# A change to a kernel

A Trainium2 kernel in raw Bass. Each change is traced through the code before it is run; then its result is given, and at the end why.

## The inputs

From the reference program:

~~~python
D_MODEL = 1024
BATCH = 1
SEQ = 256
DEPTH = 2
A_HEADS = 8
A_HEAD_DIM = 64
A_ROT_DIM = A_HEAD_DIM // 4
A_WIDTH = A_HEADS * A_HEAD_DIM
MOBA_BLOCK = 256
MOBA_TOPK = 3
MOBA_Q_CHUNK = 16
B_HEADS = 8
B_NOPE_DIM = 64
B_ROPE_DIM = 32
B_QK_DIM = B_NOPE_DIM + B_ROPE_DIM
B_V_DIM = 64
B_WIDTH = B_HEADS * B_V_DIM
B_Q_RANK = 384
B_KV_RANK = 256
ATTN_Q_BLOCK = 128
ROPE_THETA = 500000.0
N_BRANCH = 2
EPS = 1e-6
NEG = -1e30
D_FF = 2816
N_EXPERTS = 8
EXPERT_TOPK = 2
N_DENSE = (DEPTH + 1) // 2
N_MOE = DEPTH // 2
IN_SPLITS = (A_WIDTH, A_WIDTH, A_WIDTH, B_Q_RANK, B_KV_RANK, B_ROPE_DIM, N_BRANCH * D_MODEL)
IN_WIDTH = sum(IN_SPLITS)
SPLIT_IDX = tuple(int(v) for v in np.cumsum(IN_SPLITS)[:-1])
kernel_name = "hybrid_moba_mla_gated_moe_block"
_drawn_inputs = setup_inputs
def setup_inputs(seed: int = 0) -> dict:
    key = jax.random.key(seed)
    ks = jax.random.split(key, 24)
    f32 = jnp.float32
    def w(k, shape, fan_in):
        return jax.random.normal(k, shape, f32) * (fan_in ** -0.5)
    def g(k, shape):
        return 1.0 + 0.1 * jax.random.normal(k, shape, f32)
    return {
        "x": jax.random.normal(ks[0], (BATCH, SEQ, D_MODEL), f32),
        "attn_norm": g(ks[1], (DEPTH, D_MODEL)),
        "w_in": w(ks[2], (DEPTH, D_MODEL, IN_WIDTH), D_MODEL),
        "moba_q_norm": g(ks[3], (DEPTH, A_HEAD_DIM)),
        "moba_k_norm": g(ks[4], (DEPTH, A_HEAD_DIM)),
        "mla_cq_norm": g(ks[5], (DEPTH, B_Q_RANK)),
        "w_uq": w(ks[6], (DEPTH, B_Q_RANK, B_HEADS * B_QK_DIM), B_Q_RANK),
        "mla_ckv_norm": g(ks[7], (DEPTH, B_KV_RANK)),
        "w_ukv": w(ks[8], (DEPTH, B_KV_RANK, B_HEADS * (B_NOPE_DIM + B_V_DIM)), B_KV_RANK),
        "mla_q_norm": g(ks[9], (DEPTH, B_QK_DIM)),
        "mla_k_norm": g(ks[10], (DEPTH, B_QK_DIM)),
        "w_branch_a": w(ks[11], (DEPTH, A_WIDTH, D_MODEL), A_WIDTH),
        "w_branch_b": w(ks[12], (DEPTH, B_WIDTH, D_MODEL), B_WIDTH),
        "w_out": w(ks[13], (DEPTH, D_MODEL, D_MODEL), D_MODEL),
        "ffn_norm": g(ks[14], (DEPTH, D_MODEL)),
        "dense_w_gate_up": w(ks[15], (N_DENSE, D_MODEL, 2 * D_FF), D_MODEL),
        "dense_w_down": w(ks[16], (N_DENSE, D_FF, D_MODEL), D_FF),
        "router_w": w(ks[17], (N_MOE, D_MODEL, N_EXPERTS), D_MODEL),
        "expert_w_gate_up": w(ks[18], (N_MOE, N_EXPERTS, D_MODEL, 2 * D_FF), D_MODEL),
        "expert_w_down": w(ks[19], (N_MOE, N_EXPERTS, D_FF, D_MODEL), D_FF),
    }
def setup_inputs(seed=0):
    import zlib
    import numpy as np
    out = dict(_drawn_inputs(seed))
    spreads = {}
    factors = {}
    for name, (base, spread) in spreads.items():
        noise = np.random.default_rng([zlib.crc32(name.encode()), seed]).standard_normal(out[name].shape)
        drawn = base * np.exp(spread * noise) if base else spread * noise
        out[name] = __import__('jax').numpy.asarray(drawn.astype(out[name].dtype))
    for name, factor in factors.items():
        out[name] = (out[name] * factor).astype(out[name].dtype)
    return out
~~~

## The kernel

This version passes the check below. Parts that the changes do not touch are left out, as marked.

~~~python
import math
from contextlib import ExitStack
import numpy as np
import concourse.bass as bass
from concourse import mybir
F32 = mybir.dt.float32
F32R = mybir.dt.float32r
I32 = mybir.dt.int32
BF16 = mybir.dt.bfloat16
ALU = mybir.AluOpType
ACT = mybir.ActivationFunctionType
AX_X = mybir.AxisListType.X
P = 128
D = 1024
T = 256
NT = T // P
DT = D // P
DEPTH = 2
# ... lines 19 to 21 left out
HEADS = 8
A_DIM, A_ROT = 64, 16
B_NOPE, B_ROT, B_V = 64, 32, 64
B_DIM = B_NOPE + B_ROT
WIDTH = HEADS * A_DIM
Q_RANK, KV_RANK = 384, 256
LOW = Q_RANK + KV_RANK + B_ROT
OFF_Q, OFF_K, OFF_V, OFF_LOW = 0, WIDTH, 2 * WIDTH, 3 * WIDTH
OFF_GATE = OFF_LOW + LOW
DFF = 2816
NEXP, TOPK = 8, 2
# ... lines 33 to 35 left out
FF_W = (512, 512, 512, 512, 384, 384)
FF_AT = (0, 512, 1024, 1536, 2048, 2432)
# ... lines 38 to 41 left out
RAW = 3
# ... lines 43 to 63 left out
UNITS = mixer_units(0) + dense_units() + mixer_units(1)
# ... lines 65 to 82 left out
        lo, hi = pieces(FF - 1 if p in (4, 5) else (p - 10) // 6)[p % 2]
# ... lines 84 to 89 left out
CONST = {}
# ... lines 91 to 94 left out
    CONST[_name] = (_at, _at + _n)
    _at += _n
NCONST = _at
# ... lines 98 to 105 left out
    halves = lambda a: (np.asarray(a, np.float32).view(np.uint32) >> 16).astype(np.uint16).view(np.float32)
# ... lines 107 to 113 left out
        both = lambda a, b: np.concatenate([a, b], 1).reshape(NT, P, rot).transpose(1, 0, 2).reshape(P, NT * rot)
# ... lines 115 to 122 left out
        self.bank, self.fill, self.free, self.done = bank, fill, free, done
# ... lines 124 to 126 left out
    def use(self, bank, evacs=1, fills=1):
        t = Tile(bank, self.fills[bank] + 1, self.drains[bank], self.drains[bank] + evacs)
        self.fills[bank] += fills
        self.drains[bank] += evacs
        return t
# ... lines 132 to 134 left out
def trunk(nc, a, out, h_rows):
    banks = Banks(8)
    tile = {}
    def plan_mixer(l):
# ... lines 139 to 142 left out
            tile["cq", l, t] = banks.use(4 + 2 * t)
            tile["ckv", l, t] = banks.use(5 + 2 * t)
# ... lines 145 to 147 left out
        for j, evacs in enumerate((2, 1, 2)):
            tile["lowT", l, j] = banks.use(4 + j, evacs)
        for t, b in enumerate((7, 0)):
            tile["v", l, t] = banks.use(b)
        for half in range(2):
            for t in range(NT):
# ... lines 154 to 159 stand in the diff
        for t in range(NT):
            for half in range(2):
                tile["ukv", l, t, half] = banks.use(4 + 2 * t + half, 2)
# ... lines 163 to 167 left out
                tile["gate", l, k // 2] = banks.use(4 + k // 2 % 2)
# ... lines 169 to 181 left out
                tile["wo", l, t, half] = banks.use(t + 2 * half)
# ... lines 183 to 188 left out
            tile["dense", t, half] = banks.use(4 + 2 * t + half, 1, 0)
# ... lines 190 to 203 left out
    for u, (kind, x0, x1, _) in enumerate(UNITS):
# ... lines 205 to 207 left out
    with ExitStack() as ctx:
        def sb(name, shape, dt=F32):
            return ctx.enter_context(nc.sbuf_tensor(name, shape, dt))
        def sem(name):
            return ctx.enter_context(nc.semaphore(name))
# ... lines 213 to 215 left out
        def over(name, shape, at, dt=F32R):
            return nc.alloc_sbuf_tensor_at(name, shape, dt, offset=at)
        ps = [ctx.enter_context(nc.psum_tensor(f"ps{b}", [P, 512], F32)) for b in range(8)]
        x = sb("x_res", [P, NT, D])
        h = sb("h_scaled", [P, NT, D])
# ... lines 221 to 226 left out
        MIX_COLS = 20224
        mix_at, mix = placed("mix", [P, MIX_COLS])
        cst = sb("cst", [P, NCONST])
        gcol = sb("gcol", [P, 2 * (2 * DT + 5)])
        g_heads = sb("g_heads", [P, DEPTH, 2 * A_DIM + 2 * B_DIM])
        router = sb("router", [P, DT, NEXP])
# ... lines 233 to 239 stand in the diff
        ms_x, rs_x = small[:, 0:2], small[:, 2:4]
        ss_low, rs_low = small[:, 4:8], small[:, 8:12]
        neg_max = small[:, 12:16].rearrange("p (b c) -> p b c", b=2)
        row_max = small[:, 16:20].rearrange("p (b c) -> p b c", b=2)
        ss_h = small[:, 20:84].rearrange("p (w c) -> p w c", w=4)
# ... lines 245 to 249 left out
            top[0] += n
            return top[0] - n
# ... lines 252 to 262 stand in the diff
        qk_b = mix[:, o_qkb:o_qkb + 2 * NT * HEADS * B_DIM].rearrange("p (w t c) -> p w t c", w=2, t=NT)
        o_ta = part(4 * 4 * P)
        qkT_a = mix[:, o_ta:o_ta + 4 * 4 * P].rearrange("p (g c) -> p g c", g=4)
        prod = mix[:, o_ta:o_ta + 4 * T].rearrange("p (b c) -> p b c", b=2)
# ... lines 267 to 279 left out
        d_act = mix[:, o:o + NT * 512].rearrange("p (t c) -> p t c", t=NT)
        o = part(NT * 512)
        d_hid = mix[:, o:o + NT * 512].rearrange("p (t c) -> p t c", t=NT)
# ... lines 283 to 316 left out
        raw_in = [sem(f"raw{r}_in") for r in range(RAW)]
        hi_ready = sem("hi_ready")
        split = sem("split")
        used = sem("used")
# ... lines 321 to 327 stand in the diff
        half_set = sem("half_set")
        gcol_turned = sem("gcol_turned")
        gcol_set = sem("gcol_set")
# ... lines 331 to 337 stand in the diff
        low_rstd = sem("low_rstd")
# ... lines 339 to 342 left out
        sq_used = sem("sq_used")
# ... lines 344 to 354 left out
        d_silu = sem("d_silu")
        d_hid_done = sem("d_hid_done")
# ... lines 357 to 364 left out
        e_silu = sem("e_silu")
# ... lines 366 to 386 left out
        items_known = sem("items_known")
# ... lines 388 to 393 stand in the diff
        def view(b, *shape):
            n = math.prod(shape)
            flat = ps[b][:, 0:n]
            return flat if len(shape) == 1 else flat.rearrange("p (a c) -> p a c", a=shape[0])
        def unit_use(u):
# ... lines 399 to 403 left out
            return filled[tile[t_].bank], tile[t_].fill
        G0 = {"attn": 0, "ffn": DT, "cq": 2 * DT, "ckv": 2 * DT + 3}
        GN = {"attn": DT, "ffn": DT, "cq": 3, "ckv": 2}
        GL = 2 * DT + 5
        def gain(l, name, j):
# ... lines 409 to 415 stand in the diff
            def rows(ap):
                return ap.rearrange("(k p) c -> p k c", p=P)
            def source(kind, x0, x1):
                if kind == "low":
                    return 2, LOW, a["w_in"][x0, x1 * 2 * P:(x1 + 1) * 2 * P, OFF_LOW:OFF_LOW + LOW]
                if kind in ("q", "k", "v"):
                    at = {"q": OFF_Q, "k": OFF_K, "v": OFF_V}[kind]
# ... lines 423 to 432 left out
                if kind == "wo":
                    return 2, D, a["w_out"][x0, x1 * 2 * P:(x1 + 1) * 2 * P, :]
                if kind == "gu":
                    at, w = FF_AT[x0] + (x1 // 2) * DFF, FF_W[x0]
# ... lines 437 to 445 stand in the diff
                k, c, src = source(kind, x0, x1)
                sp.dma_start(raw[r][:, 0:k * c].rearrange("p (k c) -> p k c", k=k), rows(src)).then_inc(raw_in[r], 16)
            def load_up(i, p, e, j, piece, first):
                w, at, half = FF_W[j], FF_AT[j] + (piece // 2) * DFF, piece % 2
                n = (p if first and p < 4 else p - 2) % E_RAW
                dst = e_raw[raw_of(p, first)][:, 0:4 * w].rearrange("p (k c) -> p k c", k=4)
                src = a["expert_w_gate_up"][0, e][half * 4 * P:(half + 1) * 4 * P, at:at + w]
                sp.dma_start(dst, rows(src)).then_inc(unit_in[n], 16)
            def load_dn(p, e, j, piece, first):
                lo, hi = pieces(j)[piece]
                n = (p if first and p < 4 else p - 2) % E_RAW
                dst = e_raw[raw_of(p, first)][:, 0:(hi - lo) * D].rearrange("p (k c) -> p k c", k=hi - lo)
                src = a["expert_w_down"][0, e][FF_AT[j] + lo * P:FF_AT[j] + hi * P, :]
# ... lines 459 to 497 left out
        def _(pe):
            def fill(t):
                pe.wait_ge(drained[t.bank], t.free)
            def start(t):
                if t.free:
                    fill(t)
            def evacuated(t):
                pe.wait_ge(drained[t.bank], t.done)
# ... lines 506 to 519 left out
            def done_with(last, u):
# ... lines 521 to 532 stand in the diff
                    cq, ckv = tile["cq", l, t], tile["ckv", l, t]
                    start(cq)
                    start(ckv)
# ... lines 536 to 581 left out
                for half in range(2):
                    u = U["uq", l, half]
                    ready(u)
                    for t in range(NT):
# ... lines 586 to 589 left out
                        last.then_inc(filled[t_.bank], 1)
                pe.wait_ge(qk_normed, 4 * l + 2)
                for hp in range(4):
                    t_ = tile["aT", l, hp]
                    start(t_)
                    for w in range(2):
                        for t in range(NT):
# ... lines 597 to 602 stand in the diff
                        both = qkT_a[lo:lo + A_DIM, k // 2, :]
                    else:
                        both = qkT_b[0:B_DIM, k - HEADS, :]
                    return both[:, 0:T], both[:, T:2 * T]
                def scores(k):
# ... lines 608 to 612 left out
                    pe.matmul(ps[t_.bank][:, P:3 * P], q[:, P:T], key, start=True, stop=True).then_inc(filled[t_.bank], 1)
# ... lines 614 to 621 left out
                    t_ = tile["gate", l, k // 2]
# ... lines 623 to 736 left out
                            t_ = tile["wo", l, t, half]
# ... lines 738 to 760 left out
                    evacuated(tile["wo", DEPTH - 1, t, half])
# ... lines 762 to 767 left out
            def dense():
# ... lines 769 to 822 left out
                for t in range(NT):
# ... lines 824 to 829 stand in the diff
                                if b == BLOCKS[j] - 1:
# ... lines 831 to 833 left out
            def routing():
# ... lines 835 to 848 left out
                logits(1, 1).then_inc(filled[r_.bank], 1)
                t_ = tile["rank"]
                start(t_)
                chosen, before, every = chosen_b, con("earlier").bitcast(BF16), con("ones").bitcast(BF16)
                bank = ps[t_.bank]
                n_ = tile["total"]
                start(n_)
# ... lines 856 to 861 stand in the diff
                pe.matmul(bank[:, 8:16], before, chosen[:, 1, :], start=False, stop=True, skip_group_check=True).then_inc(filled[t_.bank], 1)
                for t in range(NT):
                    cols = slice(8 * t, 8 * t + 8)
# ... lines 865 to 870 stand in the diff
                pe.matmul(out_, l_hi, w_lo[q][:, cols], start=False, stop=False, skip_group_check=True)
# ... lines 872 to 881 stand in the diff
                    q = split_of(p, first)
                    for kk in range(4):
                        kt = 4 * (piece % 2) + kk
                        last = three_e(ps[piece // 2][:, 0:w], [part_[:, kt, :] for part_ in eT], q,
                                       slice(kk * w, (kk + 1) * w), kt == 0, kt == DT - 1)
                    last.then_inc(e_used, 1)
            def down_e(i, j, first):
# ... lines 889 to 891 left out
                for piece, (lo, hi) in enumerate(pieces(j)):
                    p = dn_pos(j) + piece
                    pe.wait_ge(e_split, unit_no(i, p) + 1)
                    for b in range(lo, hi):
                        for half in range(2):
                            at = (b - lo) * D + half * 512
# ... lines 898 to 911 left out
            def turn_e(i, j, first):
                pe.wait_ge(hid_done, i * FF + (j + 1))
                if not (first and j == 0):
                    pe.wait_ge(e_turned, i * FF + j)
                for b in range(BLOCKS[j]):
                    last = pe.transpose(ps[2][:, b * P:(b + 1) * P], e_hid[:, b * P:(b + 1) * P], ident)
                last.then_inc(turn_done, 1)
# ... lines 919 to 943 left out
            def item(i, first=False):
# ... lines 945 to 947 left out
                if first:
# ... lines 949 to 955 stand in the diff
                    turn_e(i, j, first)
# ... lines 957 to 960 left out
            def finish_items(i):
                pe.wait_ge(e_turned, i * FF + FF)
                pe.wait_ge(e_split, i * PER_ITEM + PER_ITEM)
                for half in range(2):
                    for piece, (lo, hi) in enumerate(pieces(FF - 1)):
                        for b in range(lo, hi):
                            at = (b - lo) * D + half * 512
# ... lines 968 to 981 stand in the diff
            gather_first()
# ... lines 983 to 991 left out
        @block.scalar
# ... lines 993 to 1005 stand in the diff
                    act.wait_ge(*unit_use(u - SPLIT))
                act.copy(w_hi[u % SPLIT][:, 0:SIZE[u]], raw[u % RAW][:, 0:SIZE[u]]).then_inc(hi_ready, 1)
            def square(n, t):
                if n == 0:
                    act.wait_ge(x_in[t], 16)
                for half in range(2) if n else ():
# ... lines 1012 to 1019 stand in the diff
                        kt = 4 * g + m
# ... lines 1021 to 1034 stand in the diff
                hi(u0 + 4)
                hi(u0 + 5)
# ... lines 1037 to 1039 left out
                act.wait_ge(low_sq, 4 * (l + 1))
                for w, name in enumerate("qk"):
                    hi(u0 + 8 + 2 * w)
# ... lines 1043 to 1052 stand in the diff
                    full(t_)
                    for n, r in enumerate(rs):
                        g = gain(l, "cq", r) if r < 3 else gain(l, "ckv", r - 3)
                        act.mul(lowT[0][:, r, :], ps[t_.bank][:, n * T:(n + 1) * T], g).then_inc(lowT_hi_set, 1)
                hi(u0 + 12)
                hi(u0 + 13)
# ... lines 1059 to 1065 stand in the diff
                    for t, (lo, hi_) in enumerate(((0, P), (P, 3 * P))):
                        last = act.activation(pr[:, k % 2, lo:hi_], sc[:, k % 2, lo:hi_], ACT.Exp,
                                              bias=neg_max[:, k % 2, t:t + 1], accum_out=row_sum[:, b, t, hd:hd + 1])
                    last.then_inc(exp_done, 1)
                act.wait_ge(sq_used, 4 * l + 1)
                n = HEADS * B_DIM // 2
                for half in range(2):
                    for t in range(NT):
                        t_ = tile["uq", l, t, half]
                        full(t_)
                        at = (2 * t + half) * n
# ... lines 1077 to 1099 left out
                for t in range(NT):
                    for half in range(2):
                        t_ = tile["ukv", l, t, half]
                        act.wait_ge(drained[t_.bank], t_.done)
                act.wait_ge(sq_used, 4 * l + 2)
# ... lines 1105 to 1107 left out
                for k in range(16):
# ... lines 1109 to 1112 left out
                    copy_out(pT[:, k % 2, :], t_, ps[t_.bank][:, 0:3 * P])
                    if k + 1 < 16:
# ... lines 1115 to 1125 stand in the diff
                        hd = k - B_TURNS[0]
                        t_ = tile["bT", l, hd]
                        full(t_)
                        copy_out(qkT_b[0:B_DIM, hd, :], t_, ps[t_.bank][0:B_DIM, :])
# ... lines 1130 to 1132 left out
                for g in range(8):
                    t_ = tile["gate", l, g]
                    act.wait_ge(drained[t_.bank], t_.done)
                both = gate.rearrange("p (b m) c -> p b (m c)", b=2)
# ... lines 1137 to 1147 left out
            def used_values(l, k):
                if k % 4 == 3:
                    t_ = tile["y", l, k // 4]
                    act.wait_ge(filled[t_.bank], t_.fill)
                else:
                    act.wait_ge(pv_done, 12 * l + k - k // 4 + 1)
            def turned_y(l, b):
                for j in range(2):
                    t_ = tile["yT", l, b, j]
                    full(t_)
                    act.copy(yT[0][:, 4 * b + 2 * j:4 * b + 2 * j + 2, :], view(t_.bank, 2, T)).then_inc(yT_hi_set, 1)
            def dense():
                def silu(j, t):
# ... lines 1161 to 1167 stand in the diff
                        act.copy(d_hidT[j % 2][0][:, 0:BLOCKS[j], t * P:(t + 1) * P],
                                 view((4 if j == 0 else 2) + t, BLOCKS[j], P)).then_inc(d_turned_hi, 1)
                for u in range(U["gu", 0, 0], U["dn", FF - 1, 0]):
                    kind, j, p, _ = UNITS[u]
# ... lines 1172 to 1183 left out
            def copy_high_e(i, p, first=False):
# ... lines 1185 to 1187 left out
                if isinstance(n, int) and n < SPLIT:
                    act.wait_ge(*unit_use(NU - SPLIT + n))
# ... lines 1190 to 1209 stand in the diff
            hi(30)
# ... lines 1211 to 1225 stand in the diff
                act.dma_start(h_rows[t * P:(t + 1) * P, :], h[:, t, :]).then_inc(h_out, 16)
            square(3, 0)
# ... lines 1228 to 1297 left out
        def _(dve):
# ... lines 1299 to 1303 left out
            def full(t_):
                dve.wait_ge(filled[t_.bank], t_.fill)
            def lo(u):
                q, m = u % SPLIT, SIZE[u]
# ... lines 1308 to 1318 stand in the diff
                        kt = 4 * g + m
                        cols = slice(t * P, (t + 1) * P)
                        dve.scalar_tensor_tensor(
                            out=hT_lo[:, kt, cols], in0=ps[t_.bank][:, m * P:(m + 1) * P], scalar=gain(*NORM_GAIN[n], kt),
                            in1=hT_hi[:, kt, cols].bitcast(F32), op0=ALU.mult, op1=ALU.subtract).then_inc(drained[t_.bank], 1)
            def head_pieces(l, w):
# ... lines 1325 to 1332 left out
                rs = rs_h[:, w, :].unsqueeze(2).broadcast_to([P, NT * HEADS, dim])
# ... lines 1334 to 1340 left out
                def scale():
# ... lines 1342 to 1354 left out
            def mixer(l):
                u0 = U["low", l, 0]
                lo(u0 + 4)
                lo(u0 + 5)
# ... lines 1359 to 1364 stand in the diff
                        dve.wait_ge(drained[t_.bank], t_.done)
                        dve.tensor_scalar(low[:, t, lo_:hi], low[:, t, lo_:hi], rs_low[:, 2 * t + j:2 * t + j + 1], None,
                                          ALU.mult).then_inc(low_scaled, 1)
                def sum_squares(w):
                    dve.wait_ge(sq_ready, 4 * l + w + 1)
                    dim = B_DIM if w >= 2 else A_DIM
                    dve.reduce_sum(ss_h[:, w, :], sq[w % 2][:, 0:NT * HEADS * dim].rearrange("p (h c) -> p h c", c=dim),
                                   AX_X).then_inc(sq_used, 1)
# ... lines 1373 to 1398 left out
                for j, rs in enumerate(((0, 1), (2,), (3, 4))):
                    t_ = tile["lowT", l, j]
                    dve.wait_ge(lowT_hi_set, 5 * l + rs[-1] + 1)
                    for n, r in enumerate(rs):
                        g = gain(l, "cq", r) if r < 3 else gain(l, "ckv", r - 3)
                        dve.scalar_tensor_tensor(out=lowT[1][:, r, :], in0=ps[t_.bank][:, n * T:(n + 1) * T], scalar=g,
                                                 in1=lowT[0][:, r, :].bitcast(F32), op0=ALU.mult, op1=ALU.subtract).then_inc(
                            drained[t_.bank], 1)
                lo(u0 + 12)
                heads_a(1)
# ... lines 1409 to 1414 stand in the diff
                sum_squares(3)
                for t in range(NT):
                    for half in range(2):
                        t_ = tile["uq", l, t, half]
                        dve.wait_ge(drained[t_.bank], t_.done)
                def take_y(quad):
# ... lines 1421 to 1425 left out
                    full(t_)
# ... lines 1427 to 1432 stand in the diff
                        dve.wait_ge(yT_hi_set, 4 * l + 2 * b + j + 1)
                        ms = slice(4 * b + 2 * j, 4 * b + 2 * j + 2)
                        dve.tensor_tensor(yT[1][:, ms, :], view(t_.bank, 2, T), yT[0][:, ms, :].bitcast(F32),
                                          ALU.subtract).then_inc(drained[t_.bank], 1)
                pieces_b = head_pieces(l, 2) + head_pieces(l, 3)
                splits = {5 + 2 * n: u0 + 16 + n for n in range(6)}
                for k in range(AHEAD, 16):
                    softmax_max(k)
                    for piece in pieces_b[B_PIECES[k]]:
# ... lines 1442 to 1452 stand in the diff
                def merged_low(m):
                    dve.wait_ge(merged_hi_set, DT * l + m + 1)
                    dve.tensor_tensor(merged[1][:, m, :], prod[:, m % 2, 0:T], merged[0][:, m, :].bitcast(F32),
                                      ALU.subtract).then_inc(merged_ready, 1)
                for m in range(DT):
# ... lines 1458 to 1460 left out
                    if m > 1:
                        dve.wait_ge(merged_ready, DT * l + m - 1)
# ... lines 1463 to 1474 left out
            def add_to_x(t, *key, halves=range(2)):
                for half in halves:
# ... lines 1477 to 1482 left out
                    dve.tensor_tensor(xs, xs, ps[t_.bank][:, :], ALU.add).then_inc(drained[t_.bank], 1)
            def dense():
                def hidden(j, t):
# ... lines 1486 to 1492 stand in the diff
                        cols = slice(t * P, (t + 1) * P)
                        parts = [part_[:, 0:BLOCKS[j], cols] for part_ in d_hidT[j % 2]]
                        dve.tensor_tensor(parts[1], view((4 if j == 0 else 2) + t, BLOCKS[j], P), parts[0].bitcast(F32),
                                          ALU.subtract).then_inc(d_turned, 1)
                for u in range(U["gu", 0, 0], U["dn", FF - 1, 0]):
                    kind, j, p, _ = UNITS[u]
# ... lines 1499 to 1506 left out
            def turned_x(t):
                t_ = tile["xT", t, 1]
                full(t_)
                dve.tensor_copy(xT[:, 4:8, t * P:(t + 1) * P], view(t_.bank, 4, P)).then_inc(drained[t_.bank], 1)
            def gained(t):
                dve.wait_ge(norm_rstd, 6 + t + 1)
                dve.scalar_tensor_tensor(out=h[:, t, :], in0=x[:, t, :], scalar=rs_x[:, t:t + 1], in1=g_row, op0=ALU.mult,
                                         op1=ALU.mult).then_inc(h_gained, 1)
            def low_of_unit(no, raw_, q, m):
                dve.wait_ge(e_hi_ready, no)
                dve.tensor_tensor(w_lo[q][:, 0:m], e_raw[raw_][:, 0:m], w_hi[q][:, 0:m].bitcast(F32),
# ... lines 1518 to 1535 stand in the diff
            dve.tensor_tensor(router[:, :, :], router[:, :, :], ffn.unsqueeze(2).broadcast_to([P, DT, NEXP]),
# ... lines 1537 to 1558 stand in the diff
            add_to_x(0, "wo", 1)
            dve.wait_ge(g_row_in, 16)
            gained(0)
# ... lines 1562 to 1646 left out
            def item(i, first=False):
                for p in range(PER_ITEM):
# ... lines 1649 to 1657 left out
                        turned_low_e(i * FF, BLOCKS[-1])
# ... lines 1659 to 1664 stand in the diff
                    if p > 9 and p % 6 == 0 and p < PER_ITEM:
# ... lines 1666 to 1688 left out
            for k in range(PASSES):
                at = 1 + k * NEXP
                if k:
                    dve.scalar_tensor_tensor(out=route[:, 0:2, at:at + NEXP], in0=sign, scalar=float(-k * CAP), in1=others,
                                             op0=ALU.add, op1=ALU.add)
                for t in range(NT):
                    last = dve.tensor_copy(route[:, 3 + 2 * t, at:at + NEXP], ex[:, t, :])
# ... lines 1696 to 1702 stand in the diff
                item(i)
# ... lines 1704 to 1708 left out
        def _(pool):
            pool.memset(half_neg[:, :], -0.5).then_inc(half_set, 1)
            pool.wait_ge(half_set, 1)
            def rstd(dst, src, parts, ms_sem, n, done):
# ... lines 1713 to 1732 left out
                            t_ = tile["ckv", l, t]
# ... lines 1734 to 1787 left out
~~~

## The check

Each version is built for the chip and then run in the instruction-level simulator with its race detector on. The run must end, and the outputs must be finite and agree with the reference within bounds. A version can fail by a data race, a semaphore race, a deadlock, NaN or inf, wrong values, a read of memory that it has not written, or a refusal by the build. The simulator fills memory that was never written with NaN and refuses most reads of bytes that still belong to an earlier tile.

## Change 1, to the kernel above

~~~diff
--- before.py
+++ after.py
@@ -154,6 +154,7 @@
                 tile["uq", l, t, half] = banks.use(1 + 2 * half + t)
         for hp, b in enumerate((5, 6, 7, 0)):
             tile["aT", l, hp] = banks.use(b)
+        tile["rs", l] = banks.use(3)
         banks.turn = 0
         for k in range(AHEAD):
             tile["s", l, k] = banks.turns(4)
@@ -233,7 +234,8 @@
         small = sb("small", [P, 212])
         half_neg = sb("half_neg", [P, 16])
         chosen_b = sb("chosen_b", [P, NT, NEXP], BF16)[:, :, :]
-        gcol_rows = mix[0:2 * (2 * DT + 5), MIX_COLS - P:MIX_COLS]
+        gcol_first = mix[0:2 * DT, MIX_COLS - 2 * P:MIX_COLS - P]
+        gcol_rest = mix[0:2 * (DT + 5), MIX_COLS - P:MIX_COLS]
         def con(name):
             return cst[:, CONST[name][0]:CONST[name][1]]
         ident = con("ident")
@@ -252,11 +254,15 @@
         o_low = part(2 * NT * WIDTH + 2 * 3 * P)
         low = mix[:, o_low:o_low + NT * LOW].rearrange("p (t c) -> p t c", t=NT)
         y = mix[:, o_low:o_low + 2 * NT * WIDTH].rearrange("p (b t c) -> p b t c", b=2, t=NT)
+        spread = mix[:, o_low + 1536:o_low + 1792].rearrange("p (t c) -> p t c", t=NT)
+        ones_f = mix[:, o_low + 1792:o_low + 1920]
         o_gate = part(2 * DT * T)
         gate = mix[:, o_gate:o_gate + 2 * DT * T].rearrange("p (m c) -> p m c", m=2 * DT)
         sq = [mix[:, o_gate + w * NT * HEADS * B_DIM:o_gate + (w + 1) * NT * HEADS * B_DIM] for w in range(2)]
         o_qka = part(2 * NT * WIDTH)
         qk_a = mix[:, o_qka:o_qka + 2 * NT * WIDTH].rearrange("p (w t c) -> p w t c", w=2, t=NT)
+        warm = mix[:, o_qka:o_qka + T].bitcast(BF16)
+        rs_row = mix[:, o_qka + 2 * NT * WIDTH - T:o_qka + 2 * NT * WIDTH]
         o_v = part(2 * NT * WIDTH)
         v = mix[:, o_v:o_v + 2 * NT * WIDTH].rearrange("p (b t c) -> p b t c", b=2, t=NT)
         o_qkb = part(2 * NT * HEADS * B_DIM)
@@ -321,7 +327,10 @@
         filled = [sem(f"bank{b}_filled") for b in range(8)]
         drained = [sem(f"bank{b}_drained") for b in range(8)]
         x_in = [sem(f"x{t}_in") for t in range(NT)]
+        ident_in = sem("ident_in")
         const_in = sem("const_in")
+        rs_spread = sem("rs_spread")
+        first_gain_in = sem("first_gain_in")
         gain_in = sem("gain_in")
         heads_in = sem("heads_in")
         router_in = sem("router_in")
@@ -331,7 +340,6 @@
         norm_sq = sem("norm_sq")
         norm_ms = sem("norm_ms")
         norm_rstd = sem("norm_rstd")
-        h_scaled = sem("h_scaled")
         hT_hi_set = sem("hT_hi_set")
         low_sq = sem("low_sq")
         low_ms = sem("low_ms")
@@ -388,6 +396,7 @@
         first_sel = sem("first_sel")
         first_rows = sem("first_rows")
         first_staged = sem("first_staged")
+        warm_set = sem("warm_set")
         sel_ready = sem("sel_ready")
         staged = sem("staged")
         dve_step = sem("dve_step")
@@ -409,7 +418,8 @@
             c = DEPTH * G0[name] + l * GN[name] + j
             return gcol[:, c:c + 1]
         NORM_GAIN = ((0, "attn"), (0, "ffn"), (1, "attn"))
-        GAIN_ROW_DMAS = 4
+        GAIN_ROW_DMAS = 3
+        FIRST_GAINS = 2 * DT
         block = ctx.enter_context(nc.Block())
         @block.sync
         def _(sp):
@@ -437,9 +447,21 @@
                     return 4, w, a["dense_w_gate_up"][0, (x1 % 2) * 4 * P:(x1 % 2 + 1) * 4 * P, at:at + w]
                 lo, hi = pieces(x0)[x1]
                 return hi - lo, D, a["dense_w_down"][0, FF_AT[x0] + lo * P:FF_AT[x0] + hi * P, :]
-            for t in range(NT):
+            def load_x(t):
                 sp.dma_start(x[:, t, :], a["x"][0, t * P:(t + 1) * P, :]).then_inc(x_in[t], 16)
+            def load_constants():
+                sp.dma_start(cst[:, P:], a["consts"][:, P:]).then_inc(const_in, 16)
+                at = 0
+                for w, n in (("moba_q_norm", A_DIM), ("moba_k_norm", A_DIM), ("mla_q_norm", B_DIM), ("mla_k_norm", B_DIM)):
+                    sp.dma_start(g_heads[:, :, at:at + n], a[w].partition_broadcast(P)).then_inc(heads_in, 16)
+                    at += n
+                sp.dma_start(router[:, :, :], a["router_w"][0].rearrange("(k p) e -> p k e", p=P)).then_inc(router_in, 16)
+            load_x(0)
             for u, (kind, x0, x1, _) in enumerate(UNITS):
+                if u == 1:
+                    load_x(1)
+                if u == RAW:
+                    load_constants()
                 r = u % RAW
                 if u >= RAW:
                     sp.wait_ge(split, u - RAW + 1)
@@ -521,12 +543,15 @@
                 if used_tile[u] is None:
                     last.then_inc(used, 1)
             def turn_normed(n, t):
-                pe.wait_ge(h_scaled, 2 * n + t + 1)
+                if n == 0:
+                    pe.wait_ge(x_in[t], 16)
                 for g in range(2):
+                    if n:
+                        evacuated(tile["wo", 0, t, g] if n == 1 else tile["dense", t, g])
                     t_ = tile["hT", n, t, g]
                     start(t_)
                     for m in range(4):
-                        last = pe.transpose(ps[t_.bank][:, m * P:(m + 1) * P], h[:, t, (4 * g + m) * P:(4 * g + m + 1) * P], ident)
+                        last = pe.transpose(ps[t_.bank][:, m * P:(m + 1) * P], x[:, t, (4 * g + m) * P:(4 * g + m + 1) * P], ident)
                     last.then_inc(filled[t_.bank], 1)
             def mixer(l):
                 for t in range(NT):
@@ -597,6 +622,11 @@
                             last = pe.transpose(ps[t_.bank][:, (2 * w + t) * P:(2 * w + t + 1) * P],
                                                 qk_a[:, w, t, hp * P:(hp + 1) * P], ident)
                     last.then_inc(filled[t_.bank], 1)
+                pe.wait_ge(rs_spread, l + 1)
+                t_ = tile["rs", l]
+                start(t_)
+                pe.matmul(ps[t_.bank][:, 0:T], ones_f, spread.rearrange("p t c -> p (t c)"), start=True,
+                          stop=True).then_inc(filled[t_.bank], 1)
                 def q_k(k):
                     if k < HEADS:
                         lo = (k % 2) * A_DIM
@@ -824,6 +854,8 @@
                     for p, (lo, hi) in enumerate(pieces(j)):
                         if t == 0:
                             ready(U["dn", j, p])
+                        if t == 1 and p == 1:
+                            turn_normed(2, 0)
                         for b in range(lo, hi):
                             for half in range(2):
                                 last = down(j, p, t, half, b)
@@ -856,6 +888,9 @@
                 total = ps[n_.bank]
                 pe.matmul(total[:, 0:16], before, every[:, 0:16], start=True, stop=False, skip_group_check=True)
                 pe.matmul(total[:, 8:16], every, every[:, 0:8], start=False, stop=False, skip_group_check=True)
+                both = cst[:, CONST["earlier"][0]:CONST["ones"][1]].bitcast(BF16)
+                for _ in range(12):
+                    pe.matmul(ps[1][:, 0:2 * P], before, both, start=True, stop=True)
                 pe.wait_ge(sel_bits, 1)
                 pe.matmul(bank[:, 0:8], before, chosen[:, 0, :], start=True, stop=True, skip_group_check=True)
                 pe.matmul(bank[:, 8:16], every, chosen[:, 0, :], start=True, stop=False, skip_group_check=True)
@@ -865,6 +900,8 @@
                     pe.matmul(total[:, cols], every, chosen[:, 0, :], start=False, stop=False, skip_group_check=True)
                     last = pe.matmul(total[:, cols], every, chosen[:, 1, :], start=False, stop=True, skip_group_check=True)
                 last.then_inc(filled[n_.bank], 1)
+                for _ in range(14):
+                    pe.matmul(ps[1][:, 0:2 * P], before, both, start=True, stop=True)
             def three_e(out_, left, q, cols, first, final):
                 l_hi, l_lo = left
                 pe.matmul(out_, l_hi, w_hi[q][:, cols], start=first, stop=False, skip_group_check=True)
@@ -872,10 +909,14 @@
                 return pe.matmul(out_, l_lo, w_hi[q][:, cols], start=False, stop=final, skip_group_check=True)
             def gate_up_e(i, j, first):
                 w = FF_W[j]
-                if not (first and j == 0):
+                if first and j == 1:
+                    pe.wait_ge(e_silu, 1)
+                elif not (first and j == 0):
                     pe.wait_ge(hid_done, i * FF + j)
                 for piece in range(4):
                     p = up_at(j) + piece
+                    if first and j == 1 and piece == 2:
+                        turn_e(i, 0, first)
                     if first and j == 0 and piece < 2:
                         pe.wait_ge(gath_lo, piece + 1)
                     pe.wait_ge(e_split, unit_no(i, p) + 1)
@@ -949,7 +990,8 @@
                     places(1)
                 else:
                     down_last(i)
-                turn_e(i, 0, first)
+                if not first:
+                    turn_e(i, 0, first)
                 for j in range(1, FF):
                     gate_up_e(i, j, first)
                     down_e(i, j - 1, first)
@@ -968,14 +1010,22 @@
                             last = three_e(ps[4 + half][:, :], [part_[:, b, :] for part_ in e_hidT],
                                            split_of(piece, False), slice(at, at + 512), False, b == BLOCKS[-1] - 1)
                     last.then_inc(e_used, 1)
-            pe.wait_ge(const_in, 16)
+            pe.wait_ge(warm_set, 1)
+            for _ in range(12):
+                pe.matmul(ps[6][:, :], warm[:, 0:P], warm, start=True, stop=True)
+            pe.wait_ge(ident_in, 16)
+            pe.wait_ge(first_gain_in, 16)
+            pe.transpose(ps[7][:, 0:FIRST_GAINS], gcol_first, ident[0:FIRST_GAINS, 0:FIRST_GAINS]).then_inc(gcol_turned, 1)
+            turn_normed(0, 0)
+            for _ in range(12):
+                pe.matmul(ps[6][:, :], warm[:, 0:P], warm, start=True, stop=True)
             pe.wait_ge(gain_in, 16 * GAIN_ROW_DMAS)
-            pe.transpose(ps[7][:, 0:2 * GL], gcol_rows, ident[0:2 * GL, 0:2 * GL]).then_inc(gcol_turned, 1)
-            turn_normed(0, 0)
+            n = 2 * GL - FIRST_GAINS
+            pe.transpose(ps[6][:, FIRST_GAINS:2 * GL], gcol_rest, ident[0:n, 0:n]).then_inc(gcol_turned, 1)
             mixer(0)
             dense()
-            turn_normed(2, 0)
             mixer(1)
+            pe.wait_ge(const_in, 16)
             routing()
             for b in range(8):
                 pe.wait_ge(drained[b], bank_done[b])
@@ -993,13 +1043,17 @@
         def _(act):
             def full(t_):
                 act.wait_ge(filled[t_.bank], t_.fill)
-            act.dma_start(cst[:, :], a["consts"]).then_inc(const_in, 16)
-            for name, w, n in (("attn", "attn_norm", DT), ("ffn", "ffn_norm", DT), ("cq", "mla_cq_norm", 3),
-                               ("ckv", "mla_ckv_norm", 2)):
-                r = DEPTH * G0[name]
-                act.dma_start(gcol_rows[r:r + DEPTH * n, :], a[w].rearrange("l (r c) -> (l r) c", c=P)).then_inc(gain_in, 16)
+            act.dma_start(gcol_first, a["attn_norm"].rearrange("l (r c) -> (l r) c", c=P)).then_inc(first_gain_in, 16)
+            act.dma_start(cst[:, 0:P], a["consts"][:, 0:P]).then_inc(ident_in, 16)
+            for name, w, n in (("ffn", "ffn_norm", DT), ("cq", "mla_cq_norm", 3), ("ckv", "mla_ckv_norm", 2)):
+                r = DEPTH * G0[name] - FIRST_GAINS
+                act.dma_start(gcol_rest[r:r + DEPTH * n, :], a[w].rearrange("l (r c) -> (l r) c", c=P)).then_inc(gain_in, 16)
+            act.wait_ge(half_set, 1)
+            act.activation(ss_h[:, 0, :], half_neg[:, :], ACT.Square)
             def copy_out(dst, t_, src):
                 act.copy(dst, src).then_inc(drained[t_.bank], 1)
+            def scaled_out(dst, t_, src, t):
+                act.mul(dst, src, rs_x[:, t:t + 1]).then_inc(drained[t_.bank], 1)
             def hi(u):
                 act.wait_ge(raw_in[u % RAW], 16 * (u // RAW + 1))
                 if u >= SPLIT:
@@ -1012,8 +1066,8 @@
                     t_ = tile["dense", t, half] if n == 2 else tile["wo", n // 2, t, half]
                     act.wait_ge(drained[t_.bank], t_.done)
                 act.activation(h[:, t, :], x[:, t, :], ACT.Square, scale=1.0 / 32, accum_out=ms_x[:, t:t + 1]).then_inc(norm_sq, 1)
-            def hT_high(n, t):
-                for g in range(2):
+            def hT_high(n, t, halves=range(2)):
+                for g in halves:
                     t_ = tile["hT", n, t, g]
                     full(t_)
                     for m in range(4):
@@ -1021,14 +1075,15 @@
                         act.mul(hT_hi[:, kt, t * P:(t + 1) * P], ps[t_.bank][:, m * P:(m + 1) * P],
                                 gain(*NORM_GAIN[n], kt)).then_inc(hT_hi_set, 1)
             def low_out(l, t):
+                act.wait_ge(norm_rstd, 4 * l + t + 1)
                 for name, j, n, at in (("cq", 0, Q_RANK, 0), ("ckv", 1, KV_RANK, Q_RANK)):
                     t_ = tile[name, l, t]
                     full(t_)
                     c = 2 * t + j
                     act.activation(mix[:, o_gate + c * Q_RANK:o_gate + c * Q_RANK + n], ps[t_.bank][:, 0:n], ACT.Square,
-                                   accum_out=ss_low[:, c:c + 1]).then_inc(low_sq, 1)
+                                   scale=rs_x[:, t:t + 1], accum_out=ss_low[:, c:c + 1]).then_inc(low_sq, 1)
                     m = n if name == "cq" else LOW - Q_RANK
-                    copy_out(low[:, t, at:at + m], t_, ps[t_.bank][:, 0:m])
+                    scaled_out(low[:, t, at:at + m], t_, ps[t_.bank][:, 0:m], t)
             def mixer(l):
                 u0 = U["low", l, 0]
                 low_out(l, 0)
@@ -1043,10 +1098,11 @@
                     for t in range(NT):
                         t_ = tile[name, l, t]
                         full(t_)
-                        last = act.activation(sq[w][:, t * WIDTH:(t + 1) * WIDTH], ps[t_.bank][:, :], ACT.Square)
+                        last = act.activation(sq[w][:, t * WIDTH:(t + 1) * WIDTH], ps[t_.bank][:, :], ACT.Square,
+                                              scale=rs_x[:, t:t + 1])
                         if t == NT - 1:
                             last.then_inc(sq_ready, 1)
-                        copy_out(qk_a[:, w, t, :], t_, ps[t_.bank][:, :])
+                        scaled_out(qk_a[:, w, t, :], t_, ps[t_.bank][:, :], t)
                     hi(u0 + 9 + 2 * w)
                 for j, rs in enumerate(((0, 1), (2,), (3, 4))):
                     t_ = tile["lowT", l, j]
@@ -1059,7 +1115,7 @@
                 for t in range(NT):
                     t_ = tile["v", l, t]
                     full(t_)
-                    copy_out(v[:, 0, t, :], t_, ps[t_.bank][:, :])
+                    scaled_out(v[:, 0, t, :], t_, ps[t_.bank][:, :], t)
                 def exponentials(k):
                     act.wait_ge(max_ready, 16 * l + k + 1)
                     b, hd = k // HEADS, k % HEADS
@@ -1115,11 +1171,6 @@
                         exponentials(k + 1)
                     if k % 2:
                         g = k // 2
-                        t_ = tile["gate", l, g]
-                        full(t_)
-                        if g == 0:
-                            act.wait_ge(sq_used, 4 * l + 4)
-                        copy_out(gate[:, 2 * g:2 * g + 2, :], t_, view(t_.bank, 2, T))
                         if g < 7:
                             hi(u0 + 17 + g)
                     if k in B_TURNS:
@@ -1161,7 +1212,9 @@
                     act.wait_ge(*unit_use(U["gu", j, 1]))
                     if j:
                         act.wait_ge(d_hid_done, 2 * j)
-                    act.activation(d_act[:, t, 0:FF_W[j]], ps[t][:, 0:FF_W[j]], ACT.Silu).then_inc(d_silu, 1)
+                    else:
+                        act.wait_ge(norm_rstd, 2 + t + 1)
+                    act.activation(d_act[:, t, 0:FF_W[j]], ps[t][:, 0:FF_W[j]], ACT.Silu, scale=rs_x[:, t:t + 1]).then_inc(d_silu, 1)
                 def turned_high(j):
                     for t in range(NT):
                         act.wait_ge(d_turn, 2 * j + t + 1)
@@ -1190,20 +1243,16 @@
                 else:
                     act.wait_ge(e_used, n + (1 - SPLIT))
                 act.copy(w_hi[q][:, 0:m], e_raw[raw_of(p, first)][:, 0:m]).then_inc(e_hi_ready, 1)
-            square(0, 0)
-            square(0, 1)
+            act.wait_ge(gcol_set, 1)
+            hT_high(0, 0, (0,))
             hi(0)
-            at = 0
-            for w, n in (("moba_q_norm", A_DIM), ("moba_k_norm", A_DIM), ("mla_q_norm", B_DIM), ("mla_k_norm", B_DIM)):
-                act.dma_start(g_heads[:, :, at:at + n], a[w].partition_broadcast(P)).then_inc(heads_in, 16)
-                at += n
-            act.dma_start(router[:, :, :], a["router_w"][0].rearrange("(k p) e -> p k e", p=P)).then_inc(router_in, 16)
-            act.wait_ge(gcol_set, 1)
-            hT_high(0, 0)
+            hT_high(0, 0, (1,))
             hi(1)
             hi(2)
             hi(3)
             hT_high(0, 1)
+            square(0, 0)
+            square(0, 1)
             mixer(0)
             square(1, 0)
             hi(29)
@@ -1211,15 +1260,15 @@
             hT_high(1, 0)
             hi(31)
             hi(32)
+            hT_high(1, 1)
             square(1, 1)
-            hT_high(1, 1)
             dense()
+            hT_high(2, 0)
+            hi(67)
             square(2, 0)
-            hi(67)
-            hT_high(2, 0)
-            square(2, 1)
             hi(68)
             hT_high(2, 1)
+            square(2, 1)
             mixer(1)
             def keep_rows(t):
                 act.wait_ge(h_gained, t + 1)
@@ -1308,11 +1357,8 @@
                 dve.wait_ge(hi_ready, u + 1)
                 dve.tensor_tensor(w_lo[q][:, 0:m], raw[u % RAW][:, 0:m], w_hi[q][:, 0:m].bitcast(F32),
                                   ALU.subtract).then_inc(split, 1)
-            def normed(n, t):
-                dve.wait_ge(norm_rstd, 2 * n + t + 1)
-                dve.tensor_scalar(h[:, t, :], x[:, t, :], rs_x[:, t:t + 1], None, ALU.mult).then_inc(h_scaled, 1)
-            def hT_low(n, t):
-                for g in range(2):
+            def hT_low(n, t, halves=range(2)):
+                for g in halves:
                     t_ = tile["hT", n, t, g]
                     dve.wait_ge(hT_hi_set, 16 * n + 8 * t + 4 * g + 4)
                     for m in range(4):
@@ -1359,6 +1405,11 @@
                 lo(u0 + 6)
                 lo(u0 + 7)
                 dve.wait_ge(low_rstd, l + 1)
+                dve.wait_ge(norm_rstd, 4 * l + NT)
+                dve.memset(ones_f, 1.0)
+                for t in range(NT):
+                    last = dve.tensor_scalar(spread[:, t, :], ident, rs_x[:, t:t + 1], None, ALU.mult)
+                last.then_inc(rs_spread, 1)
                 for t in range(NT):
                     for j, (lo_, hi) in enumerate(((0, Q_RANK), (Q_RANK, Q_RANK + KV_RANK))):
                         t_ = tile[("cq", "ckv")[j], l, t]
@@ -1409,6 +1460,9 @@
                 lo(u0 + 13)
                 sum_squares(2)
                 lo(u0 + 14)
+                t_ = tile["rs", l]
+                full(t_)
+                dve.tensor_copy(rs_row, ps[t_.bank][:, 0:T]).then_inc(drained[t_.bank], 1)
                 for k in range(AHEAD):
                     softmax_max(k)
                 lo(u0 + 15)
@@ -1427,6 +1481,11 @@
                     dve.tensor_tensor(y[:, b, :, q * T:(q + 1) * T].rearrange("p t (h c) -> p t h c", c=A_DIM),
                                       ps[t_.bank][:, :].rearrange("p (t h c) -> p t h c", t=NT, c=A_DIM),
                                       inv.unsqueeze(3).broadcast_to([P, NT, 4, A_DIM]), ALU.mult).then_inc(drained[t_.bank], 1)
+                def take_gates(g):
+                    t_ = tile["gate", l, g]
+                    full(t_)
+                    dve.tensor_tensor(gate[:, 2 * g:2 * g + 2, :], view(t_.bank, 2, T), rs_row.unsqueeze(1).broadcast_to([P, 2, T]),
+                                      ALU.mult).then_inc(drained[t_.bank], 1)
                 def yT_low(b):
                     for j in range(2):
                         t_ = tile["yT", l, b, j]
@@ -1442,11 +1501,15 @@
                         piece()
                     if k in splits:
                         lo(splits[k])
+                    if k >= 4 and k % 2 == 0:
+                        take_gates(k // 2 - 2)
                     if k >= 6 and (k - 6) % 4 == 0:
                         take_y((k - 6) // 4)
                     if k == 15:
                         yT_low(0)
+                take_gates(6)
                 lo(u0 + 22)
+                take_gates(7)
                 take_y(3)
                 lo(u0 + 23)
                 yT_low(1)
@@ -1486,7 +1549,8 @@
                     dve.wait_ge(d_silu, 2 * j + t + 1)
                     dve.wait_ge(*unit_use(U["gu", j, 3]))
                     w = FF_W[j]
-                    dve.tensor_tensor(d_hid[:, t, 0:w], d_act[:, t, 0:w], ps[2 + t][:, 0:w], ALU.mult).then_inc(d_hid_done, 1)
+                    dve.scalar_tensor_tensor(out=d_hid[:, t, 0:w], in0=ps[2 + t][:, 0:w], scalar=rs_x[:, t:t + 1],
+                                             in1=d_act[:, t, 0:w], op0=ALU.mult, op1=ALU.mult).then_inc(d_hid_done, 1)
                 def turned_low(j):
                     for t in range(NT):
                         dve.wait_ge(d_turned_hi, 2 * j + t + 1)
@@ -1518,18 +1582,20 @@
                                   ALU.subtract).then_inc(e_split, 1)
             def split_low_e(i, p, first=False):
                 low_of_unit(unit_no(i, p) + 1, raw_of(p, first), split_of(p, first), unit_size(p))
-            dve.wait_ge(const_in, 16)
+            dve.memset(mix[:, o_qka:o_qka + T], 1.0).then_inc(warm_set, 1)
             dve.wait_ge(gcol_turned, 1)
-            dve.tensor_copy(gcol[:, :], ps[7][:, 0:2 * GL]).then_inc(gcol_set, 1)
-            normed(0, 0)
+            dve.tensor_copy(gcol[:, 0:FIRST_GAINS], ps[7][:, 0:FIRST_GAINS]).then_inc(gcol_set, 1)
+            dve.wait_ge(gcol_set, 1)
+            hT_low(0, 0, (0,))
             lo(0)
-            dve.wait_ge(gcol_set, 1)
-            hT_low(0, 0)
-            normed(0, 1)
+            hT_low(0, 0, (1,))
+            dve.wait_ge(gcol_turned, 2)
+            dve.tensor_copy(gcol[:, FIRST_GAINS:], ps[6][:, FIRST_GAINS:2 * GL]).then_inc(gcol_set, 1)
             lo(1)
             lo(2)
             lo(3)
             hT_low(0, 1)
+            dve.wait_ge(const_in, 16)
             dve.wait_ge(heads_in, 16 * 4)
             dve.wait_ge(router_in, 16)
             ffn = gcol[:, DEPTH * G0["ffn"] + DT:DEPTH * G0["ffn"] + 2 * DT]
@@ -1537,22 +1603,18 @@
                               ALU.mult).then_inc(router_set, 1)
             mixer(0)
             add_to_x(0, "wo", 0)
-            normed(1, 0)
             lo(29)
             lo(30)
             hT_low(1, 0)
             add_to_x(1, "wo", 0)
             lo(31)
-            normed(1, 1)
             lo(32)
             hT_low(1, 1)
             dense()
             add_to_x(0, "dense")
-            normed(2, 0)
+            hT_low(2, 0)
             lo(67)
             add_to_x(1, "dense")
-            hT_low(2, 0)
-            normed(2, 1)
             lo(68)
             hT_low(2, 1)
             mixer(1)
@@ -1659,6 +1721,7 @@
                     if p == (8 if first else 6):
                         hidden_e(i, 0, unit_no(i, 3) + 1)
                         if first:
+                            gained(1)
                             places_next(1)
                     if p == 9:
                         turned_low_e(i * FF + 1, BLOCKS[0])
@@ -1696,7 +1759,6 @@
             step(last)
             one_hot(1, 1)
             split_low_e(0, 3, True)
-            gained(1)
             item(0, True)
             last = dve.value_load(last_item[0:1, 0:1], min_val=NEXP - 1, max_val=ITEMS - 1)
             with dve.Fori(1, NEXP) as i:
~~~

### Trace

1. Hunks in order.
 - `plan_mixer`: `tile["rs", l]` on bank 3, between `aT` and `turns`.
 - `gcol_rows` becomes `gcol_first` (16 rows) and `gcol_rest` (26 rows) at the end of `mix`.
 - `spread`, `ones_f` at o_low+1536..1920; `warm` at the start of qk_a; `rs_row` over the last 256 columns of qk_a.
 - Semaphores `ident_in`, `rs_spread`, `first_gain_in`, `warm_set` added; `h_scaled` removed.
 - SP: x and constant loads interleaved with the units.
 - PE: `turn_normed` transposes raw x; ones matmul into bank 3; `turn_normed(2, 0)` inside dense; filler matmuls into bank 1 and bank 6; `turn_e(0, 0)` moved into `gate_up_e`.
 - ACT: rs scaling moved to evacuation; gate copy removed; order of `square` and `hT_high`.
 - DVE: `normed` removed, `spread`, `rs_row`, `take_gates`, split gcol copy, `gained(1)` moved into `item`.

2. Gain columns. GL=21, so 42 columns in all. FIRST_GAINS=16: attn occupies DEPTH*G0=0..15. `gcol_rest` rows: ffn 16-16=0..15, cq 32-16=16..21, ckv 38-16=22..25, total 26 = 2*(8+5). n=42-16=26, and the output `ps[6][:, 16:42]` is 26 columns. Three rest DMAs match GAIN_ROW_DMAS=3. Counts agree.

3. Are the startup PSUM writes on banks 6 and 7 ordered against tiles there? Bank 7 receives the gain transpose; DVE waits `gcol_turned` 1 and copies from it. `turn_normed(0, 0)` follows on PE and uses the `hT` banks, whose lines are left out. Before the change the transpose into ps[7] was likewise followed at once by `turn_normed(0, 0)`. Bank 6 now takes warm matmuls, 12 before and 12 after `turn_normed(0, 0)`, then `gcol_rest`, which DVE reads after `gcol_turned` 2. The next tiles printed on those banks are `cq` for t=1 on 4+2=6 and `ckv` for t=1 on 7. Does the first tile on 6 overwrite before the DVE copy? `start(t)` skips the wait when `t.free` is 0. The cq fill for t=1 needs hT of t=1, and the low matmul for a unit needs its `split`; `lo(1)` comes after the gcol copy on DVE, while `lo(0)` precedes it. A matmul of unit 0 for t=1 needs hT_low(0, 1), which is after `lo(3)`, also after the copy. That requires PE to wait for hT of t=1, in left-out lines, as it must for correctness. The hT tiles of t=1 could sit on bank 6 only if the left-out plan puts them there; the old code protected ps[7] only, since `gcol_set` preceded all h readiness.

4. Does the first part of `mix` hold the initial data? `gcol_first` sits at MIX_COLS-256..-128, `gcol_rest` at the last 128. The old code used only the last 128. The new 128 columns belong to whichever part ends the mix layout, whose offsets are partly omitted; those parts are written later than the gain transpose, through mixer phases gated by PE output. `warm` lies at o_qka, 256 fp32 columns, viewed as 512 bf16. The memset writes 1.0 fp32, whose halves are 0x3F80 and 0, both finite bf16. `warm[:, 0:P]` and a 512-column moving operand fit. ACT writes qk_a only after the q tiles are filled, and PE issues those matmuls after its warm matmuls; matmuls start and complete in order per the Trainium skill's TensorE page, so the filled count covers the reads.

5. The `ss_h[:, 0, :]` write by ACT from `half_neg[:, :]`: 16 columns each, waits `half_set` 1. Pool's own `half_set` wait is an increase to 1 only. DVE later writes ss_h in `sum_squares(0)` after `sq_ready`, an ACT increment behind this activation. Ordered.

6. `rs_x` life. `ms_x` and `rs_x` are two columns reused for n=0..3. Reads for n=0: low_out, q/k squares and copies, v copies on ACT, `spread` on DVE. Next `rs_x` write follows `square(1, t)` on ACT, which waits for the wo banks drained, later on the same queue than the v copies; ACT is FIFO and norm_sq fires afterwards. Spread on DVE precedes the aT path. Fine. For n=1: ACT silu and DVE hidden read `rs_x` throughout dense. square(2, 0) now comes after `hT_high(2, 0)`, `hi(67)` and waits for dense tiles drained, which DVE does after all `hidden`. Pool's write to rs_x is behind `norm_sq`. For n=2: read to v; n=3 `square(3, 0)` after mixer(1). `gained` waits norm_rstd 6+t+1. Closes.

7. norm_rstd counts. low_out(l): 4*l+t+1, with n=2l, so 2n+t+1. Right. spread: 4l+2. Silu: 2+t+1. hidden on DVE reads rs_x after d_silu, which ACT issued past that wait for j=0; covered.

8. Deadlock at startup: does ACT's low_out wait for rstd, which needs square(0,t), issued before mixer(0)? Yes, `square(0, 0)` and `square(0, 1)` stand ahead. For n=1 the `square(1, 1)` follows `hT_high(1, 1)` and precedes dense. square(1, 1) waits for wo drained, which add_to_x(1) on DVE gives before `lo(31)`. For n=2, square(2, 0) needs `add_to_x(0, "dense")`, ahead of hT_low(2, 0). DVE `hT_low(2, 0)` waits hT_hi_set from ACT `hT_high(2, 0)`, which waits PE `turn_normed(2, 0)`. That sits in dense at the last j (t==1, p==1) and waits `evacuated(tile["dense", 0, g])`; DVE add_to_x(0) needs dense t=0 filled, incremented at the last block of t=0, before t=1 begins. Then is `hi(67)` behind anything? PE `turn_normed(2, 0)` precedes only p=1 of t=1; `ready` for p=1 was at t=0. No cycle. But where does t=1 turn? In mixer `for t in range(NT)` with left-out lines, as for n=0.

9. Is DVE's x update visible to PE's transposes? With `h_scaled` gone, `evacuated(tile["wo", 0, t, g])` waits drained for the half. Group g transposes x columns 512g..512g+511, matching half g. For n=0, `x_in[t]` is waited. For x being overwritten at n=1 by add_to_x(t, "dense"): far later. The hT tiles' `start` waits the bank free. Closes. ACT `square` writes h; `turn_normed` no longer reads h, so no hazard between these two.

10. `spread` and `ones_f` against `low`: low covers NT*672=1344 columns from o_low, and spread starts at 1536. y covers 2048, so spread aliases y b=1 at 1536..1920. For l=1, spread is written after low_rstd; previous y readers are PE y transposes of mixer 0, finished long before. y writes at take_y follow `full` on tiles that PE fills after the ones matmul. `spread` closes.

11. `rs_row` aliases qk_a's last 256 columns, which is w=1, t=1, columns 256..511: k heads 4..7 of t=1. DVE writes it at `dve.tensor_copy(rs_row, ...)` after `full(rs)`. The PE matmul for `rs` is issued after all four `aT` transposes, in order, so filled of rs implies qk_a was read. DVE's own heads_a work on qk_a is upstream. rs_row is then read by take_gates through gate 7, and the next mixer's qk_a write is later. `tensor_copy` then `take_gates` on DVE has the waits of `softmax_max` on DVE's own increments between. Closes.

12. Bank 3 tile order: uq uses 1+2*half+t, so half=1, t=0 is bank 3, a predecessor. `rs` waits its drain, by Pool or DVE at `tile["uq"]`. ACT copies uq before it calls `exponentials`; PE's wait on uq drain occurs before scores. DVE: `sum_squares(2)` (needing uq squares by ACT), `lo(u0+14)`, then `full(rs)`. Does ACT's uq evacuation need anything from PE after `rs`? It needs `sq_used` and uq filled, both earlier. Then the turns(4) tiles count bank 3 after `rs`, consistent with PE order. Drain completes before softmax. No cycle.

13. Gates. `gate` aliases `sq` (o_gate). ACT formerly waited `sq_used` 4l+4; now DVE writes gate at k>=4, after its own `sum_squares(3)`, in order. Yet DVE reading sq then writing gate on one engine: the waits of `softmax_max` on DVE's own increments stand between. Gate g=0 taken at k=4; g=k//2-2 gives 0..5 at k=4..14, then 6 and 7. Gate tiles alternate banks 4 and 5: PE fills gate g only after g-2 drained.

14. Does that chain cycle? Formerly ACT drained gate g at k=2g+1; now DVE drains at k=2g+4. PE fills gate tiles at k, key `k // 2`, so gate g spans k=2g, 2g+1; gate g+2 starts at k=2g+4 and needs the DVE drain at its iteration 2g+4. DVE reaches take_gates in iteration k=2g+4 after `softmax_max(k)`, needing scores of k, which PE issues AHEAD of its trip. take_y(k=6) needs `exp_done` for heads 0..3 and y quad 0 (values 0..3), which PE fills before that trip. Sound. bT turns drain by ACT on other lines; ACT's final wait `drained >= t_.done` for all 8 gates holds after gates 6, 7 are taken, with `lo(u0+22)` needing `hi(u0+22)`: g=5 gives u0+22 at k=11, and u0+23 at k=13, both before that wait. Closes.

15. Routing filler into ps[1] on PE: banks 0 to 3 then hold e gate-up outputs in `ps[piece // 2]`, bank 1 for pieces 2, 3. Routing matmuls already waited for x complete. `wo` for t=1, half 0 (bank 1) must be drained before the logits of t=1. The left-out plan lines place `rank`, `total`, `xT` and the logits tile, so a clash there cannot be shown. `before` and `both` are const columns and `const_in` is awaited by PE just ahead of `routing()`.

16. `turn_e` move. In item 0, j=1: PE waits `e_silu` 1, so ACT has read bank 0 (pieces 0, 1) before it is rewritten; pieces 2, 3 rewrite bank 1 only after `turn_e` waited hid_done 1, when DVE had read bank 1. DVE issues `hidden_e(i, 0, ...)` at p==8, and ahead of `turn_e` PE uses four plus two units, so the split of p=8 needs no use behind `turn_e`. No cycle.

17. `gained(1)` now follows `hidden_e(0, 0)`. Its consumer is `keep_rows(1)`, with `act.wait_ge(h_gained, t + 1)`. If ACT called it before the first silu, a cycle would stand; the call lies in left-out lines, so no finding.

18. Second gain copy: `gcol_set` reaches 2, but only 1 is awaited. DVE's `ffn` read follows `hT_low(0, 1)`. The VectorE page warns that program order is no read-after-write fence on that engine, though an intervening operation removes the stale read; `lo(1)` to `hT_low(0, 1)` intervene. A semaphore round trip exists if PE awaits a split of units 1 to 3 before turning t=1, in left-out lines. ACT's cq reads come after `low_scaled`, behind the copy. This remains a possible race, not a certain one.

19. Weighing: the scaling algebra is complete (low, q, k, v, gates, silu and up branch), and tile counts and waits agree. The riskiest new access is the router's read of `gcol` ffn columns, covered by later DVE work and the `hT_hi_set` wait; next is the moved `gained(1)`. The forecast is that it passes, with a data race as the main alternative.

Verdict before the run: it passes the check (chance of passing: 62 in 100).

### Result

The version passed the check.

## Why change 1 passed

A near version failed with a data race:

~~~text
PsumBankConflict: PSUM bank conflict (core 0): PE WRITE(ps7) and the earlier DVE READ(ps7) both use PSUM bank 7, partitions 0-31, and nothing orders them: the earlier instruction is DVE instruction #2 and engine PE is only synchronized with DVE instructions through #1.
Prior Instruction I-8308 : DVE TensorCopy wait:S[gcol_turned]>=1 out=[dt.float32@gcol_set:[[42, 128], [1, 16]]] in=[dt.float32@ps7_set:[[512, 128], [1, 16]]]  update:S[gcol_set]++1
[cut]
~~~

From that version to this one:

~~~diff
--- before.py
+++ after.py
@@ -1022,5 +1022,5 @@
             pe.wait_ge(gain_in, 16 * GAIN_ROW_DMAS)
             n = 2 * GL - FIRST_GAINS
-            pe.transpose(ps[7][:, FIRST_GAINS:2 * GL], gcol_rest, ident[0:n, 0:n]).then_inc(gcol_turned, 1)
+            pe.transpose(ps[6][:, FIRST_GAINS:2 * GL], gcol_rest, ident[0:n, 0:n]).then_inc(gcol_turned, 1)
             mixer(0)
             dense()
@@ -1591,5 +1591,5 @@
             hT_low(0, 0, (1,))
             dve.wait_ge(gcol_turned, 2)
-            dve.tensor_copy(gcol[:, FIRST_GAINS:], ps[7][:, FIRST_GAINS:2 * GL]).then_inc(gcol_set, 1)
+            dve.tensor_copy(gcol[:, FIRST_GAINS:], ps[6][:, FIRST_GAINS:2 * GL]).then_inc(gcol_set, 1)
             lo(1)
             lo(2)
~~~

The place most likely to break is the second gain transpose, issued on PE while DVE may still be copying the first sixteen columns out of bank 7. In the failing version PE wrote `ps[7][:, FIRST_GAINS:2 * GL]`. The message pairs that PE write with DVE instruction #2, the `TensorCopy` that waits `gcol_turned` 1, and says PE was synchronized with DVE only through #1. By the code, #1 is the `memset` that increments `warm_set`, the only DVE semaphore value PE awaits before that point in the printed startup lines; `gcol_set` is awaited by ACT and DVE, not by PE.

The columns are disjoint (0–15 against 16–41), but the PSUM page states that two engines must not touch one bank and quadrant at once, whatever the columns. Here `pe.transpose(ps[6][:, FIRST_GAINS:2 * GL], ...)` targets another bank. Bank 6 had only PE's own `warm` matmuls in the printed startup lines, and matmuls complete in order. DVE reads it after `dve.wait_ge(gcol_turned, 2)`.

In the kernel before the change, one transpose filled all 42 columns of bank 7 and one copy read them, so no second write met that read.

The trace in hindsight. Right, but step 3 decided only half. It asked whether later tiles overwrite bank 6 and whether `gcol_rest` is read in order; it never asked why the second transpose avoids bank 7, where the first copy is unordered against PE. That is the line the near run tests.

Two asides are false by the printed code, though the verdict does not rest on them. Step 12 has bank 3's `uq` tile drained "by Pool or DVE", but the printed DVE line only waits on `drained`, the PSUM page bars GpSimd from PSUM, and the same step then gives the evacuation to ACT. Step 15 says that banks 0 to 3 hold the gate-up outputs, but `piece` runs from 0 to 3, so `ps[piece // 2]` is bank 0 or 1 only; bank 2 takes the transposes of `turn_e`.

Steps 3, 4, 8, 15, 17 and 18 rested on left-out lines: the hT banks, the tail of the `mix` layout, the t=1 turn, the routing tiles, the `keep_rows` call and the PE wait on a split. The pass settles for the simulator the race left open in step 18, the cycle in step 17 and the bank doubts in steps 3 and 15. It settles nothing about the chip.

To carry over. When one PSUM fill and its evacuation are split in two, check that the second PE write either targets another bank or quadrant or is ordered with the first reader by a wait, since disjoint columns of one bank and quadrant still collide.
